# A change to a kernel

A Trainium2 kernel in raw Bass. Each change is traced through the code before it is run; then its result is given, and at the end why.

## The inputs

From the reference program:

~~~python
D_MODEL = 2048
BATCH = 1
SEQ = 512
DEPTH = 1
DEC_BATCH = 8
DEC_SEQ = 1
PAST_LEN = 4096
PAGE_SIZE = 128
D_MIX = D_MODEL
LRU_WIDTH = D_MIX // 2
LRU_HEADS = 8
LRU_BLOCK = LRU_WIDTH // LRU_HEADS
LRU_C = 8.0
CONV_W = 4
GDN_HEADS = 8
GDN_DK = 128
GDN_DV = (D_MIX - LRU_WIDTH) // GDN_HEADS
GDN_QK_WIDTH = GDN_HEADS * GDN_DK
GDN_V_WIDTH = GDN_HEADS * GDN_DV
GDN_CONV_DIM = 2 * GDN_QK_WIDTH + GDN_V_WIDTH
GDN_CHUNK = 64
IN_COLS = 2 * LRU_WIDTH + GDN_CONV_DIM + GDN_V_WIDTH + 2 * GDN_HEADS
N_MEM = 256
XA_HEADS = 4
XA_HEAD_DIM = D_MODEL // XA_HEADS
XA_WIDTH = XA_HEADS * XA_HEAD_DIM
D_FF = -(-8 * D_MODEL // (3 * 256)) * 256
EPS = 1e-6
kernel_name = 'hymba_rglru_gdn_memxattn_decoder_step'
F32 = jnp.float32
~~~

The reference program's inputs, by name, type and shape:

~~~text
x_prompt: float32 [1, 512, 2048]
x_sample: float32 [8, 1, 2048]
mem_prompt: float32 [1, 256, 2048]
state_lru_conv: float32 [1, 8, 3, 1024]
state_lru_h: float32 [1, 8, 1024]
state_gdn_conv: float32 [1, 8, 3, 3072]
state_gdn_S: float32 [1, 8, 8, 128, 128]
cache_mem_k: float32 [1, 8, 256, 4, 512]
cache_mem_v: float32 [1, 8, 256, 4, 512]
norm_mix_pre: float32 [1, 2048]
norm_mix_post: float32 [1, 2048]
w_in: float32 [1, 2048, 6160]
lru_conv_w: float32 [1, 4, 1024]
lru_conv_b: float32 [1, 1024]
lru_gate_x_w: float32 [1, 8, 128, 128]
lru_gate_x_b: float32 [1, 1024]
lru_gate_a_w: float32 [1, 8, 128, 128]
lru_gate_a_b: float32 [1, 1024]
lru_lambda: float32 [1, 1024]
gdn_conv_w: float32 [1, 4, 3072]
gdn_A_log: float32 [1, 8]
gdn_dt_bias: float32 [1, 8]
gdn_norm_w: float32 [1, 128]
w_out: float32 [1, 2048, 2048]
norm_xa_pre: float32 [1, 2048]
norm_xa_post: float32 [1, 2048]
norm_mem: float32 [1, 2048]
xa_wq: float32 [1, 2048, 2048]
xa_wk: float32 [1, 2048, 2048]
xa_wv: float32 [1, 2048, 2048]
xa_wo: float32 [1, 2048, 2048]
norm_ffn_pre: float32 [1, 2048]
norm_ffn_post: float32 [1, 2048]
ffn_w_gate: float32 [1, 2048, 5632]
ffn_w_up: float32 [1, 2048, 5632]
ffn_w_down: float32 [1, 5632, 2048]
~~~

## The kernel

This version passes the check below. Parts that the changes do not touch are left out, as marked.

~~~python
from contextlib import ExitStack
import itertools
import concourse.bass as bass
from concourse import mybir
from concourse.alu_op_type import AluOpType as ALU
ACT = mybir.ActivationFunctionType
AX_X = mybir.AxisListType.X
F32 = mybir.dt.float32
F32R = mybir.dt.float32r
P = 128
EPS = 1e-6
KS = 4
COLS = 256
RAW = 4
SPLIT = 2
class Gemm:
    def __init__(self, name, sources, iters, blocks, slabs, chunks, high, low, memory=False, tokens=None):
        self.tokens = tokens
        self.name, self.sources, self.iters, self.blocks, self.slabs = name, sources, iters, blocks, slabs
        self.chunks, self.high, self.low, self.memory = chunks, high, low, memory
# ... lines 21 to 33 left out
def loop(engine, first, end, body):
    if end - first == 1:
        body(first)
    elif end > first:
        with engine.Fori(first, end) as i:
            body(i)
def build(nc, i, o):
    D = i["w_out"].shape[2]
    SEQ = i["x_prompt"].shape[1]
    B = i["x_sample"].shape[0]
    T = SEQ + B
    HALF = T // 2
    NC = D // P
    W = i["lru_lambda"].shape[1]
    LC = W // P
    H = i["gdn_A_log"].shape[1]
    QKV = i["gdn_conv_w"].shape[2]
    GC = QKV // P
# ... lines 52 to 54 left out
    TT = SEQ // P
# ... lines 56 to 70 left out
    with ExitStack() as ctx:
# ... lines 72 to 94 left out
        def after(name, count):
            return sem(name), IN_SEQUENCE[name][1] + count
# ... lines 97 to 101 left out
        ident = sb("ident", [P, P])
        ones = sb("ones", [P, P])
# ... lines 104 to 108 left out
        CH = NC * T * 4
# ... lines 110 to 115 left out
        XH, XL, H0, H1, M0, W0 = (arena0 + k * CH for k in range(6))
# ... lines 117 to 119 left out
        W0 = M1 + CH
        SLAB = KS * COLS * 4
# ... lines 122 to 148 left out
        qkv = at("qkv", [P, GC * T], F32, H0)
# ... lines 150 to 152 left out
        lru_a = at("lru_a", [P, LC, T], F32, XH + CC * P * 4)
        lru_w = at("lru_w", [P, 2, LC, P], F32, XH + CC * P * 4)
        gate_a = at("gate_a", [P, LC, T], F32, XL)
        gate_x = at("gate_x", [P, LC, T], F32, XL + HT)
        HG = H // 2
        GT = HG * P * 4
        top = [XH]
        def more(name, shape, dt=F32):
            t = at(name, shape, dt, top[0])
            size = 4
            for n in shape[1:]:
# ... lines 164 to 181 stand in the diff
        lower = more("lower", [P, P])
# ... lines 183 to 190 stand in the diff
        head_row = more("head_row", [P, 2 * H, P])
        assert top[0] <= XH + CC * P * 4
        top[0] = CONV
        bg_rows = more("bg_rows", [P, T])
        bg = more("bg", [P, TT + 1, 40])
        SPW = LC + (TT + 1) * H
        sp = [more(f"softplus{k}", [P, SPW]) for k in range(6)]
        row_par = more("row_par", [P, 2, H])
        beta = more("beta", [P, (TT + 1) * H])
        gate = more("gate", [P, (TT + 1) * H])
        gc = more("gc", [P, TT * H])
        egc = more("egc", [P, TT * H])
        begc = more("begc", [P, TT * H])
        dgc = more("dgc", [P, TT * H])
        glast = more("glast", [P, TT * H])
        o_ms = more("o_ms", [P, TT * H])
# ... lines 207 to 212 left out
        top[0] = XH
# ... lines 214 to 227 left out
        top[0] = CONV
# ... lines 229 to 283 left out
        XH_ = i["cache_mem_k"].shape[3]
        DC = D // XH_ // P
        SCALE = float(D // XH_) ** -0.5
# ... lines 287 to 289 left out
        top[0] = H0
# ... lines 291 to 296 left out
        top[0] = CONV
# ... lines 298 to 308 left out
        ps = ctx.enter_context(nc.psum_tensor("ps", [P, 8, 512], F32))
# ... lines 310 to 316 left out
        def wide(w):
            def sources(it, j, s):
                return [(slice(0, 2 * COLS), cols(w, it, j, 2, 0, s * (KS // 2), KS // 2, 2 * COLS))]
            return sources
# ... lines 321 to 325 left out
        SL = NC // KS
# ... lines 327 to 333 left out
        DB = D // COLS
# ... lines 335 to 352 left out
        PARTS = [(0, 8), (8, 20), (28, 16)]
        assert sum(n for _, n in PARTS) == FF and 28 == HS and all(n % KS == 0 for _, n in PARTS)
        UNITS = []
        n = UP
        for p, (c0, cn) in enumerate(PARTS):
# ... lines 358 to 385 left out
        assert [c for n in range(UP, END) for c in SPLITS[n]] == list(range(FF))
# ... lines 387 to 396 left out
        for t, (rows, n, _) in enumerate(row_tiles):
            per = 4 if n == P else NC
            for c in range(0, NC, per):
# ... lines 400 to 403 left out
                turns.append((t, c, per, n, to))
# ... lines 405 to 409 left out
        ROOT_AT = 3 * TT + 1
        SCALE_AT = {ROOT_AT + 1 + 3 * n: MT + n for n in range(TT + 1)}
        assert max(SCALE_AT) < g_wk.iters * g_wk.blocks * g_wk.slabs
# ... lines 413 to 434 stand in the diff
            return next((c for c in range(NC) if p0 + 4 * c // 3 == p), None)
        O_BANK = g_out[0].acc(1) * 4
        def gemm_convolved(engine, split, g, after_block, first, second):
            def body(it, start=False, end=False):
                for j in range(g.blocks):
                    for s in range(SPLIT + (not (start and j == 0)), g.slabs + SPLIT):
                        if s == g.slabs + SPLIT - 1:
# ... lines 442 to 452 left out
        def _(pool):
            pool.memset(ones[:], 1.0).then_inc(sem("consts"), 1)
            pool.memset(ident[:], 0.0).then_inc(sem("consts"), 1)
# ... lines 456 to 459 left out
            for src, dst in (("state_lru_conv", "s_lru_conv"), ("state_gdn_conv", "s_gdn_conv")):
                pool.dma_start(o[dst][0, :, 0:TAPS - 2, :], i[src][0, :, 1:TAPS - 1, :]).then_inc(sem("stored"), 16)
# ... lines 462 to 474 left out
            for c0, cn, p_out, s_out in ((0, W, "p_lru_conv", "s_lru_conv"), (W, QKV, "p_gdn_conv", "s_gdn_conv")):
                pool.dma_start(o[p_out][0, 0], e[0:TAPS - 1, c0:c0 + cn]).then_inc(sem("stored"), 16)
                pool.dma_start(o[s_out][0, :, TAPS - 2, :], e[TAPS - 1:EDGE, c0:c0 + cn]).then_inc(sem("stored"), 16)
            pool.wait_ge(*after("gates", LC))
# ... lines 479 to 481 left out
            pool.memset(upper[:], 1.0).then_inc(sem("masks0"), 1)
            pool.memset(lower[:], 1.0).then_inc(sem("masks0"), 1)
            pool.memset(blocks_mask[:], 0.0).then_inc(sem("masks0"), 1)
            pool.memset(pair_mask[:], 0.0).then_inc(sem("masks0"), 1)
# ... lines 486 to 489 left out
            pool.memset(pair_mask[:, 1:P:2], 0.0).then_inc(sem("masks"), 1)
# ... lines 491 to 494 left out
            for l in range(LEVELS):
                r = 1 << l
                odd = blocks_mask[:, l].rearrange("p (q o r) -> p q o r", o=2, r=r)[:, :, 1, :]
# ... lines 498 to 504 left out
                                   pattern=[[2 * r, n], [0, r]], channel_multiplier=-1).then_inc(sem("masks"), 1)
            pool.tensor_tensor(gy[:], gy[:], lx[:], ALU.mult).then_inc(sem("lru_out"), 1)
# ... lines 507 to 541 stand in the diff
            pool.wait_ge(*after("h_rows", 2))
            pool.dma_start(o["p_lru_h"][0], h_rows[0:1, :]).then_inc(sem("stored"), 16)
# ... lines 544 to 547 left out
            def sum_squares(g, c0, tile):
                def block(it, first=False, end=False):
                    for j in range(g.blocks - end):
                        b = g.block(it, j)
                        v = tile[:].rearrange("p c t -> p (c t)")[:, bass.ds((it * g.blocks + j) * 2 * T, 2 * T)]
# ... lines 553 to 618 left out
        def _(sp):
# ... lines 620 to 647 left out
            sp.wait_ge(sem("turned"), NC // 4)
# ... lines 649 to 675 left out
            def load_down(n):
                p, v, n0, _ = [u for u in UNITS if u[2] <= n][-1]
# ... lines 678 to 721 left out
        def _(act):
            def row_squares(tiles):
                for t in tiles:
                    rows, n, _ = row_tiles[t]
# ... lines 726 to 745 left out
                    act.wait_ge(sem("turned"), k + 1)
# ... lines 747 to 751 left out
            def gemm(g, evacuate, peel=0, final=None):
                last = g.name in (last_gemm.name, g_bg.name)
                taken, rest = evacuate if type(evacuate) is tuple else (None, evacuate)
# ... lines 755 to 803 left out
            def take_convolved(g, func, out, c0):
                def pad(m):
                    def evacuate(it, j):
                        b = acc_ready(g, it, j)
                        chunk = it * (2 * g.blocks) + (2 * j + m)
# ... lines 809 to 824 left out
                def activate(m):
                    def evacuate(it, j):
                        chunk = it * (2 * g.blocks) + (2 * j + m)
# ... lines 828 to 837 left out
            def take(g, func, out):
                def evacuate(it, j):
                    b = acc_ready(g, it, j)
                    for m in range(2):
                        chunk = it * (2 * g.blocks) + (2 * j + m)
# ... lines 843 to 857 left out
            act.activation(beta[:].rearrange("p (n h) -> p n h", h=H), bg[:, :, 0:H], ACT.Sigmoid).then_inc(sem("beta"), 1)
# ... lines 859 to 866 left out
            for c in range(2 * H):
                if c >= 2:
                    act.wait_ge(*after("l2_summed", c - 1))
                act.activation(l2_sq[:, c % 2], qkv[:, c * T:(c + 1) * T], ACT.Square).then_inc(sem("l2_squares"), 1)
# ... lines 871 to 876 left out
            act.activation(gate_a[:], gate_a[:], ACT.Tanh, scale=-0.5).then_inc(sem("lru_tanh"), 1)
# ... lines 878 to 881 left out
            act.activation(s_bg[:, 1], ps[:, 0, BH:2 * BH], ACT.Exp).then_inc(sem("s_bg_wide"), 1)
            act.wait_ge(*after("s_bg_wide", 1))
            act.wait_ge(sem("s_S_loaded"), 16 * B)
            for m in range(BH):
                ins = act.activation(s_S[:, m], s_S[:, m], ACT.Copy, scale=s_bg[:, 1, m:m + 1])
# ... lines 887 to 889 left out
            act.activation(s_t[:], s_t[:], ACT.Sqrt).then_inc(sem("s_root"), 1)
            act.wait_ge(*after("gc_ready", 1))
# ... lines 892 to 921 stand in the diff
            act.activation(o_root[:], o_ms[:], ACT.Sqrt).then_inc(sem("o_root"), 1)
            act.wait_ge(*after("lru_out", 1))
            halves = [(gy, 0), (gy, 1), (z, 0), (z, 1)]
            for g in range(2):
                act.wait_ge(*step("S_done", g, TT - 1))
            for k, (src, part) in enumerate(halves):
                if k >= 2:
                    act.wait_ge(*after("o_done", (k - 1) * H // 2))
                act.activation(x_high[:, 4 * k:4 * k + 4], src[:, part * 4 * T:(part + 1) * 4 * T].rearrange("p (c t) -> p c t", t=T),
                               ACT.Copy).then_inc(sem("mixed_high"), 1)
# ... lines 932 to 940 left out
            def take_branch(g, j):
# ... lines 942 to 946 left out
                act.activation(branch[g][:, 2 * j:2 * j + 2], acc, ACT.Copy).then_inc(sem("acc_taken"), 1)
# ... lines 948 to 998 left out
            def exponentials(h, t):
# ... lines 1000 to 1003 left out
                act.activation(probs[:, t], ps[:, h % 2 * 2 + t // 2, t % 2 * M:(t % 2 + 1) * M], ACT.Exp, bias=stats[:, 0, n:n + 1],
                               scale=SCALE, accum_out=stats[:, 1, n:n + 1]).then_inc(sem("exponentials"), 1)
# ... lines 1006 to 1023 left out
            act.activation(s_probs[0:B * XH_], ps[0:B * XH_, 0, 0:M], ACT.Exp, bias=s_stats[0:B * XH_, 1:2], scale=SCALE,
                           accum_out=s_stats[0:B * XH_, 2:3]).then_inc(sem("s_exp"), 1)
# ... lines 1026 to 1166 left out
        def _(dve):
# ... lines 1168 to 1210 left out
            def gemm(g, evacuate, peel=0):
                last = g.name in (last_gemm.name, g_bg.name)
                taken, rest = evacuate if type(evacuate) is tuple else (None, evacuate)
# ... lines 1214 to 1229 left out
            def convolve(g, c0, w0, wn, bias):
                def half(m):
                    def evacuate(it, j):
                        chunk = it * (2 * g.blocks) + (2 * j + m)
# ... lines 1234 to 1284 left out
            heads = x[:, LC:SPW].rearrange("p (n h) -> p n h", h=H)
# ... lines 1286 to 1333 left out
            def samples_start():
                for k, dst in enumerate((s_q, s_k, s_v)):
                    src = qkv[:].rearrange("p (c t) -> p t c", t=T)[:, SEQ:T, k * H:(k + 1) * H]
# ... lines 1337 to 1388 left out
            for c in range(2 * H):
# ... lines 1390 to 1392 left out
                dve.scalar_tensor_tensor(v, v, P ** -0.5 if c < H else 1.0, ps[:, b:b + 2, 0:HALF], ALU.mult, ALU.mult).then_inc(sem("normed"), 1)
            dve.wait_ge(*after("normed", 2 * H))
            dve.wait_ge(*after("beta", 1))
# ... lines 1396 to 1402 left out
            dve.tensor_tensor(dgc[:], ps[:, 4, TT * H:2 * TT * H], gc[:], ALU.subtract).then_inc(sem("gc_ready"), 1)
            dve.wait_ge(*after("gc_exps", 3))
            dve.wait_ge(*after("beta", 1))
            dve.tensor_tensor(begc[:], beta[:, 0:TT * H], egc[:], ALU.mult).then_inc(sem("gdn_small"), 1)
            for g in range(2):
                ins = dve.memset(S[g][:], 0.0)
# ... lines 1409 to 1413 left out
            dve.wait_ge(*after("S_clear", 1))
            dve.wait_ge(sem("masks"), 3 + LEVELS)
            def wide(t, n, g):
# ... lines 1417 to 1469 stand in the diff
                dve.wait_ge(*after("mixed_high", k + 1))
                if k == 1:
                    dve.wait_ge(sem("stored"), 16 * (6 + 2 + 2))
                dve.tensor_tensor(x_low[:, 4 * k:4 * k + 4], src[:, part * 4 * T:(part + 1) * 4 * T].rearrange("p (c t) -> p c t", t=T),
                                  x_high[:, 4 * k:4 * k + 4].bitcast(F32), ALU.subtract).then_inc(sem("mixed_low"), 1)
            for s in range(SPLIT):
                split_low(g_out[0], 0, s)
            for g in range(2):
                dve.wait_ge(*step("o_taken", g, TT - 1))
            dve.tensor_scalar(o_ms[:], o_ms[:], 1.0 / P, EPS, ALU.mult, ALU.add).then_inc(sem("o_ms"), 1)
# ... lines 1480 to 1758 left out
            def scale(u):
# ... lines 1760 to 1834 left out
        def _(pe):
# ... lines 1836 to 1844 left out
                    ins.then_inc(sem("turned"), 1)
# ... lines 1846 to 1938 left out
            pe.matmul(ps[:, 1, 0:BH], ones[:], s_t[:], start=True, stop=True).then_inc(sem("s_qk_ready"), 1)
# ... lines 1940 to 1946 left out
            pe.transpose(ps[0:BH, 6, P:2 * P], s_k[:], ident[:]).then_inc(sem("s_rows_ready"), 1)
            pe.wait_ge(*after("s_o_squares", 1))
            pe.matmul(ps[:, 5, 0:BH], ones[:], s_t[:], start=True, stop=True).then_inc(sem("s_o_summed"), 1)
# ... lines 1950 to 1957 left out
            pe.wait_ge(sem("masks"), 3 + LEVELS)
            pe.matmul(ps[:, 4, 0:TT * H], upper[:], gate[:, 0:TT * H], start=True, stop=True)
            pe.matmul(ps[:, 4, TT * H:2 * TT * H], ones[:], gate[:, 0:TT * H], start=True, stop=True).then_inc(sem("gc_summed"), 1)
            hx = lx[:].rearrange("p (c t) -> p c t", t=T)
            for k in range(2):
                for q in range(4):
                    ins = pe.transpose(ps[0:B + 1, 6 + k, q * P:(q + 1) * P], hx[:, 4 * k + q, SEQ - 1:T], ident[:])
                ins.then_inc(sem("h_turned"), 1)
            pe.wait_ge(*after("gdn_small", 1))
# ... lines 1967 to 2062 stand in the diff
            for h in range(H):
                pe.wait_ge(*after("o_normed", h + 1))
                if h >= 4:
                    pe.wait_ge(*after("o_done", h - 3))
                for n in range(TT):
                    c = (2 * H + h) * T + n * P
                    ins = pe.transpose(ps[:, O_BANK + h % 4, n * P:(n + 1) * P], qkv[:, c:c + P], ident[:])
                ins.then_inc(sem("o_turned"), 1)
            def group_summed(acc, bank, g, name):
# ... lines 2072 to 2083 left out
            def slab(g, p, ready=None):
                c0 = p % SL * KS
# ... lines 2086 to 2125 left out
            pe.wait_ge(sem("k_rows"), 16)
# ... lines 2127 to 2147 left out
            pe.wait_ge(sem("v_rows"), 16)
# ... lines 2149 to 2194 left out
            bank = g_o.acc(DB - 2) * 4
# ... lines 2196 to 2203 left out
            def products(n0, tiles, n, first=False):
                for s, k in enumerate(tiles):
# ... lines 2206 to 2210 left out
                    for j, (bank, (w, x)) in itertools.product(range(2 if first else 1), enumerate(PRODUCTS)):
# ... lines 2212 to 2220 left out
                        for half in ((j,) if first else range(2)):
                            kp = 2 * s + half
                            high, low = weight(w_hi[k], w, half), weight(w_lo[k], w, half)
# ... lines 2224 to 2234 left out
            def down_unit(p, w, n0, b, fresh=False):
                c0, cn = PARTS[p]
# ... lines 2237 to 2279 left out
def kernel(**inputs):
# ... lines 2281 to 2286 left out
    lc, lh, gc = (inputs[n].shape for n in ("state_lru_conv", "state_lru_h", "state_gdn_conv"))
# ... lines 2288 to 2296 left out
    ins = {n: nc.dram_tensor(f"in_{n}", a.shape, mb.dt.from_np(a.dtype), kind="ExternalInput").ap()
           for n, a in ((n, arrays[f"in_{n}"]) for n in inputs)}
# ... lines 2299 to 2302 left out
~~~

## The check

Each version is built for the chip and then run in the instruction-level simulator with its race detector on. The run must end, and the outputs must be finite and agree with the reference within bounds. A version can fail by a data race, a semaphore race, a deadlock, NaN or inf, wrong values, a read of memory that it has not written, or a refusal by the build. The simulator fills memory that was never written with NaN and refuses most reads of bytes that still belong to an earlier tile.

## Change 1, to the kernel above

~~~diff
--- before.py
+++ after.py
@@ -164,18 +164,13 @@
                 size *= n
             top[0] += (size + 31) // 32 * 32
             return t
-        half_t = [more(f"half_t{g}", [P, HG, P]) for g in range(2)]
-        vb = [more(f"vb{g}", [P, HG, P]) for g in range(2)]
-        kdec = [more(f"kdec{g}", [P, HG, P]) for g in range(2)]
-        kbg = [more(f"kbg{g}", [P, HG, P]) for g in range(2)]
-        grow = [more(f"grow{g}", [P, HG, P]) for g in range(2)]
-        inner = [more(f"inner{g}", [P, HG, P]) for g in range(2)]
-        qk = [more(f"qk{g}", [P, HG, P]) for g in range(2)]
-        inv_t = [more(f"inv_t{g}", [P, HG, P]) for g in range(2)]
-        keys = [more(f"keys{g}", [P, HG, P]) for g in range(2)]
-        values = [more(f"values{g}", [P, HG, P]) for g in range(2)]
-        inv = [more(f"inv{g}", [P, HG, P]) for g in range(2)]
-        S = [more(f"S{g}", [P, HG, P]) for g in range(2)]
+        def tiles(name):
+            return [more(f"{name}{g}", [P, HG, P]) for g in range(2)]
+        half_t, inv_t, inv = (tiles(n) for n in ("half_t", "inv_t", "inv"))
+        vb, kdec, kbg, grow, inner, qk = ([tiles(f"{n}_even")] for n in ("vb", "kdec", "kbg", "grow", "inner", "qk"))
+        for t, n in ((vb, "vb"), (kdec, "kdec")):
+            t.append(tiles(f"{n}_odd"))
+        S = tiles("S")
         LEVELS = 7
         blocks_mask = more("blocks_mask", [P, LEVELS, P])
         upper = more("upper", [P, P])
@@ -183,8 +178,14 @@
         pair_mask = more("pair_mask", [P, P])
         o_squares = more("o_squares", [P, 2, HG * P])
         h_rows = more("h_rows", [P, LC * P])
-        rest = XL + CH - top[0]
         assert top[0] <= XL + CH
+        top[0] = M0
+        for t, n in ((kbg, "kbg"), (grow, "grow"), (inner, "inner"), (qk, "qk")):
+            t.append(tiles(f"{n}_odd"))
+        assert top[0] <= M0 + LC * T * 4
+        top[0] = W0 + (RAW + 2 * SPLIT) * SLAB
+        gate_wide, decay = tiles("gate_wide"), tiles("decay")
+        assert top[0] <= nc.sbuf_usable_end
         top[0] = XH
         l2_sq = more("l2_sq", [P, 2, T])
         l2_root = more("l2_root", [P, T])
@@ -413,22 +414,34 @@
         x_order = [*range(TT // 2, TT), *range(TT // 2), TT]
         assert NC * M * 4 == TT // 2 * D * 4
         levels = range(LEVELS)
-        STEPS = {
-            "tensor": ["grow_ready", "k_turned", "kk_ready", "qk_ready", "v_turned"]
-            + ["half_ready0"] + [f"{n}{l}" for l in levels[1:] for n in ("half_ready", "inv_t_ready", "inv_ready") if (n, l) != ("inv_ready", LEVELS - 1)]
-            + ["wt_ready", "v_new_ready", "o_ready", "S_ready"],
-            "vector": ["differ", "differences", "k_rows", "v_rows", "inner", "qk"]
-            + ["half0", "inv_t0", "pairs", "inv0"]
-            + [f"{n}{l}" for l in levels[1:] for n in ("half", "inv_t", "inv") if (n, l) != ("inv", LEVELS - 1)] + ["S_done"],
-            "scalar": ["grow", "decays", "wt", "v_new", "o_taken"],
-            "pool": ["keys", "values", "gate_wide", "inner_low", "inner_beta", "qk_mask", "q_scaled"],
-        }
-        ENGINE_OF = {n: e for e, names in STEPS.items() for n in names}
+        BESIDE = {"tensor": {1: "grow_ready", 2: "kk_ready", 4: "k_turned", 5: "qk_ready", 6: "v_turned"},
+                  "vector": {1: "differ", 2: "distance", 3: "inner", 5: "qk"},
+                  "scalar": {1: "grow", 2: "decay", 4: "k_rows", 6: "v_rows"}}
+        LEVEL = {"tensor": (["half_ready"], ["inv_ready"], ["inv_t_ready"]), "vector": (["half"], [], ["inv_t"]), "scalar": ([], ["inv"], [])}
+        FIRST = {"tensor": ["half_ready0"], "vector": ["half0", "inv_t0"], "scalar": []}
+        STATE = {"tensor": (["wt_ready", "v_new_ready"], ["o_ready", "S_ready"]), "vector": ([], ["S_done"]), "scalar": (["wt", "v_new", "o_taken"], [])}
+        REST = {"tensor": [], "vector": ["pairs", "inv0"], "scalar": []}
+        def in_order(e):
+            out = [(k, 0) for k in [*BESIDE[e].values(), *FIRST[e], *REST[e]]]
+            for n in range(TT):
+                more_chunks = n + 1 < TT
+                for l in levels[1:]:
+                    ahead, turned, behind = LEVEL[e]
+                    out += [(f"{k}{l}", n) for k in ahead + (turned if l >= 2 else [])]
+                    out += [(BESIDE[e][l], n + 1)] if more_chunks and l in BESIDE[e] else []
+                    out += [(f"{k}{l}", n) for k in behind]
+                out += [(k, n) for k in STATE[e][0]] + [(k, n + 1) for k in FIRST[e] if more_chunks]
+                out += [(k, n) for k in STATE[e][1]] + [(k, n + 1) for k in REST[e] if more_chunks]
+            return out
+        COUNT = {e: {k: c + 1 for c, k in enumerate(in_order(e))} for e in BESIDE}
+        COUNT["pool"] = {(k, n): n * 5 + c + 1 for n in range(TT) for c, k in enumerate(("gate_wide", "low_beta", "inner_low", "qk_mask", "q_scaled"))}
+        ENGINE_OF = {k: e for e, counts in COUNT.items() for k, _ in counts}
         def chunk_sem(name, g):
             return sem(f"chunk_{ENGINE_OF[name]}{g}")
         def step(name, g, n):
-            names = STEPS[ENGINE_OF[name]]
-            return chunk_sem(name, g), n * len(names) + (names.index(name) + 1)
+            return chunk_sem(name, g), COUNT[ENGINE_OF[name]][name, n]
+        def column(c, n):
+            return qkv[:, c * T + n * P:c * T + (n + 1) * P]
         SLABS = DB * SL
         TURN0 = SLABS - XT
         def piece(p, p0):
@@ -507,35 +520,29 @@
             pool.wait_ge(sem("masks"), 3 + LEVELS)
             pool.wait_ge(*after("lru_scanned", 1))
             pool.wait_ge(*after("normed", 2 * H))
-            def chunk(n):
-                later = type(n) is not int
-                for g in range(2):
-                    for dst, c0, name, used in ((keys, H, "keys", "qk_ready"), (values, 2 * H, "values", "v_turned")):
-                        if later:
-                            pool.wait_ge(*step(used, g, n - 1))
-                        src = qkv[:].rearrange("p (c t) -> p c t", t=T)[:, c0 + g * HG:c0 + (g + 1) * HG, bass.ds(n * P, P)]
-                        pool.tensor_copy(dst[g][:], src).then_inc(chunk_sem(name, g), 1)
-                for g in range(2):
-                    heads = bass.ds(n * H + g * HG, HG)
-                    gw = gate[:, heads].rearrange("p (h a) -> p h a", a=1).to_broadcast([P, HG, P])
-                    up = upper[:].rearrange("p (a j) -> p a j", a=1).to_broadcast([P, HG, P])
-                    if later:
-                        pool.wait_ge(*step(f"inv_t_ready{LEVELS - 1}", g, n - 1))
-                    pool.tensor_tensor(inv[g][:], gw, up, ALU.mult).then_inc(chunk_sem("gate_wide", g), 1)
-                for g in range(2):
-                    heads = bass.ds(n * H + g * HG, HG)
-                    low = lower[:].rearrange("p (a j) -> p a j", a=1).to_broadcast([P, HG, P])
-                    up = upper[:].rearrange("p (a j) -> p a j", a=1).to_broadcast([P, HG, P])
-                    bw = beta[:, heads].rearrange("p (h a) -> p h a", a=1).to_broadcast([P, HG, P])
-                    pool.wait_ge(*step("decays", g, n))
-                    pool.tensor_tensor(inner[g][:], inner[g][:], low, ALU.mult).then_inc(chunk_sem("inner_low", g), 1)
-                    pool.wait_ge(*step("inner_low", g, n))
-                    pool.tensor_tensor(inner[g][:], inner[g][:], bw, ALU.mult).then_inc(chunk_sem("inner_beta", g), 1)
-                    pool.tensor_tensor(qk[g][:], qk[g][:], up, ALU.mult).then_inc(chunk_sem("qk_mask", g), 1)
-                    q = qkv[:].rearrange("p (c t) -> p c t", t=T)[:, g * HG:(g + 1) * HG, bass.ds(n * P, P)]
-                    pool.tensor_tensor(grow[g][:], grow[g][:], q, ALU.mult).then_inc(chunk_sem("q_scaled", g), 1)
-            chunk(0)
-            loop(pool, 1, TT, chunk)
+            def per_head(t, n, g):
+                return t[:, n * H + g * HG:n * H + (g + 1) * HG].rearrange("p (h a) -> p h a", a=1).to_broadcast([P, HG, P])
+            up, low = (t[:].rearrange("p (a j) -> p a j", a=1).to_broadcast([P, HG, P]) for t in (upper, lower))
+            for n in range(TT):
+                for g in range(2):
+                    if n:
+                        pool.wait_ge(*step("grow_ready", g, n - 1))
+                    pool.tensor_tensor(gate_wide[g][:], per_head(gate, n, g), up, ALU.mult).then_inc(chunk_sem("gate_wide", g), 1)
+                for g in range(2):
+                    if n >= 2:
+                        pool.wait_ge(*step("half_ready6", g, n - 2))
+                    pool.tensor_tensor(inner[n % 2][g][:], per_head(beta, n, g), low, ALU.mult).then_inc(chunk_sem("low_beta", g), 1)
+                for g in range(2):
+                    pool.wait_ge(*step("decay", g, n))
+                    pool.wait_ge(*step("low_beta", g, n))
+                    pool.tensor_tensor(inner[n % 2][g][:], inner[n % 2][g][:], decay[g][:], ALU.mult).then_inc(chunk_sem("inner_low", g), 1)
+                for g in range(2):
+                    if n >= 2:
+                        pool.wait_ge(*step("o_ready", g, n - 2))
+                    pool.tensor_tensor(qk[n % 2][g][:], decay[g][:], up, ALU.mult).then_inc(chunk_sem("qk_mask", g), 1)
+                for g in range(2):
+                    q = qkv[:].rearrange("p (c t) -> p c t", t=T)[:, g * HG:(g + 1) * HG, n * P:(n + 1) * P]
+                    pool.tensor_tensor(grow[n % 2][g][:], grow[n % 2][g][:], q, ALU.mult).then_inc(chunk_sem("q_scaled", g), 1)
             for g in range(2):
                 pool.wait_ge(*step("S_done", g, TT - 1))
                 pool.dma_start(o["p_gdn_S"][0, 0, g * HG:(g + 1) * HG].rearrange("h k v -> k h v"), S[g][:]).then_inc(sem("stored"), 16)
@@ -892,30 +899,73 @@
             act.activation(egc[:], gc[:], ACT.Exp).then_inc(sem("gc_exps"), 1)
             act.activation(glast[:], glast[:], ACT.Exp).then_inc(sem("gc_exps"), 1)
             act.activation(dgc[:], dgc[:], ACT.Exp).then_inc(sem("gc_exps"), 1)
-            def chunk(n):
+            def bank(k):
+                return ps[:, k, :].rearrange("p (h j) -> p h j", h=HG)
+            def by_head(dst, k, scale, n, g):
+                for h in range(HG):
+                    m = n * H + g * HG + h
+                    ins = act.activation(dst[g][:, h], ps[:, k, h * P:(h + 1) * P], ACT.Copy, scale=scale[:, m:m + 1])
+                return ins
+            def grow_taken(n):
                 for g in range(2):
                     act.wait_ge(*step("grow_ready", g, n))
-                    act.activation(grow[g][:], ps[:, 4 * g, :].rearrange("p (h j) -> p h j", h=HG), ACT.Exp).then_inc(chunk_sem("grow", g), 1)
-                    act.wait_ge(*step("differences", g, n))
-                    act.activation(inner[g][:], inner[g][:], ACT.Exp, scale=-1.0)
-                    act.activation(qk[g][:], qk[g][:], ACT.Exp).then_inc(chunk_sem("decays", g), 1)
+                    if n >= 2:
+                        act.wait_ge(*step("o_ready", g, n - 2))
+                    act.activation(grow[n % 2][g][:], bank(4 * g + 3), ACT.Exp).then_inc(chunk_sem("grow", g), 1)
+            def decays(n):
+                for g in range(2):
+                    act.wait_ge(*step("distance", g, n))
+                    act.activation(decay[g][:], decay[g][:], ACT.Exp, scale=-1.0).then_inc(chunk_sem("decay", g), 1)
+            def k_rows(n):
+                for g in range(2):
+                    act.wait_ge(*step("k_turned", g, n))
+                    if n >= 2:
+                        act.wait_ge(*step("S_ready", g, n - 2))
+                    by_head(kbg[n % 2], 4 * g + 3, begc, n, g)
+                    by_head(kdec[n % 2], 4 * g + 3, dgc, n, g).then_inc(chunk_sem("k_rows", g), 1)
+            def v_rows(n):
+                for g in range(2):
+                    act.wait_ge(*step("v_turned", g, n))
+                    by_head(vb[n % 2], 4 * g + 3, beta, n, g).then_inc(chunk_sem("v_rows", g), 1)
+            def solved(n):
+                for l in levels[1:]:
+                    if l >= 2:
+                        for g in range(2):
+                            act.wait_ge(*step(f"inv_ready{l}", g, n))
+                            act.activation(inv[g][:], bank(4 * g + 2), ACT.Copy).then_inc(chunk_sem(f"inv{l}", g), 1)
+                    if n + 1 < TT:
+                        if l == 1:
+                            grow_taken(n + 1)
+                        if l == 2:
+                            decays(n + 1)
+                        if l == 4:
+                            k_rows(n + 1)
+                        if l == 6:
+                            v_rows(n + 1)
+            def state(n):
                 for g in range(2):
                     act.wait_ge(*step("wt_ready", g, n))
-                    act.activation(kbg[g][:], ps[:, 4 * g + 3, :].rearrange("p (h j) -> p h j", h=HG), ACT.Copy, scale=-1.0).then_inc(chunk_sem("wt", g), 1)
+                    act.activation(kbg[n % 2][g][:], bank(4 * g + 2), ACT.Copy, scale=-1.0).then_inc(chunk_sem("wt", g), 1)
                 for g in range(2):
                     act.wait_ge(*step("v_new_ready", g, n))
-                    act.activation(vb[g][:], ps[:, 4 * g, :].rearrange("p (h j) -> p h j", h=HG), ACT.Copy).then_inc(chunk_sem("v_new", g), 1)
+                    act.activation(vb[n % 2][g][:], bank(4 * g), ACT.Copy).then_inc(chunk_sem("v_new", g), 1)
                 for g in range(2):
                     act.wait_ge(*step("o_ready", g, n))
-                    dst = qkv[:].rearrange("p (c t) -> p c t", t=T)[:, 2 * H + g * HG:2 * H + (g + 1) * HG, bass.ds(n * P, P)]
-                    if type(n) is not int:
+                    if n:
                         act.wait_ge(*step("o_taken", g, n - 1))
                     for h in range(HG):
+                        m = (g * HG + h) * TT + n
                         act.activation(o_squares[:, g, h * P:(h + 1) * P], ps[:, 4 * g + 1, h * P:(h + 1) * P], ACT.Square,
-                                       accum_out=o_ms[:, bass.ds((g * HG + h) * TT + n, 1)])
-                    act.activation(dst, ps[:, 4 * g + 1, :].rearrange("p (h j) -> p h j", h=HG), ACT.Copy).then_inc(chunk_sem("o_taken", g), 1)
-            chunk(0)
-            loop(act, 1, TT, chunk)
+                                       accum_out=o_ms[:, m:m + 1])
+                    dst = qkv[:].rearrange("p (c t) -> p c t", t=T)[:, 2 * H + g * HG:2 * H + (g + 1) * HG, n * P:(n + 1) * P]
+                    act.activation(dst, bank(4 * g + 1), ACT.Copy).then_inc(chunk_sem("o_taken", g), 1)
+            grow_taken(0)
+            decays(0)
+            k_rows(0)
+            v_rows(0)
+            for n in range(TT):
+                solved(n)
+                state(n)
             for s in range(SPLIT):
                 split_high(g_out[0], 0, s)
             act.wait_ge(*after("o_ms", 1))
@@ -1417,53 +1467,78 @@
                 return t[:, bass.ds(n * H + g * HG, HG)].rearrange("p (h a) -> p h a", a=1).to_broadcast([P, HG, P])
             def bank(k):
                 return ps[:, k, :].rearrange("p (h j) -> p h j", h=HG)
-            def chunk(n):
+            eye = ident[:].rearrange("p (a j) -> p a j", a=1).to_broadcast([P, HG, P])
+            mask = [blocks_mask[:, l].rearrange("p (a j) -> p a j", a=1).to_broadcast([P, HG, P]) for l in levels]
+            pairs = pair_mask[:].rearrange("p (a j) -> p a j", a=1).to_broadcast([P, HG, P])
+            def differ(n):
                 for g in range(2):
                     dve.wait_ge(*step("grow", g, n))
-                    dve.tensor_tensor(inv_t[g][:], bank(4 * g), wide(gc, n, g), ALU.subtract).then_inc(chunk_sem("differ", g), 1)
+                    if n:
+                        dve.wait_ge(*step("qk_mask", g, n - 1))
+                    dve.tensor_tensor(decay[g][:], bank(4 * g + 3), wide(gc, n, g), ALU.subtract).then_inc(chunk_sem("differ", g), 1)
+            def distance(n):
+                for g in range(2):
                     dve.wait_ge(*step("differ", g, n))
-                    dve.tensor_scalar(inner[g][:], inv_t[g][:], 0.0, None, ALU.max)
-                    dve.tensor_scalar(qk[g][:], inv_t[g][:], 0.0, None, ALU.min).then_inc(chunk_sem("differences", g), 1)
-                for g in range(2):
-                    dve.wait_ge(*step("k_turned", g, n))
-                    dve.tensor_tensor(kbg[g][:], bank(4 * g + 3), wide(begc, n, g), ALU.mult)
-                    dve.tensor_tensor(kdec[g][:], bank(4 * g + 3), wide(dgc, n, g), ALU.mult).then_inc(chunk_sem("k_rows", g), 1)
-                    dve.wait_ge(*step("v_turned", g, n))
-                    dve.tensor_tensor(vb[g][:], bank(4 * g), wide(beta, n, g), ALU.mult).then_inc(chunk_sem("v_rows", g), 1)
+                    dve.scalar_tensor_tensor(decay[g][:], decay[g][:], -1.0, decay[g][:], ALU.mult, ALU.max).then_inc(chunk_sem("distance", g), 1)
+            def inner_of(n):
                 for g in range(2):
                     dve.wait_ge(*step("kk_ready", g, n))
-                    dve.wait_ge(*step("inner_beta", g, n))
-                    dve.tensor_tensor(inner[g][:], bank(4 * g + 1), inner[g][:], ALU.mult).then_inc(chunk_sem("inner", g), 1)
+                    dve.wait_ge(*step("inner_low", g, n))
+                    dve.tensor_tensor(inner[n % 2][g][:], bank(4 * g + 3), inner[n % 2][g][:], ALU.mult).then_inc(chunk_sem("inner", g), 1)
+            def qk_of(n):
+                for g in range(2):
                     dve.wait_ge(*step("qk_ready", g, n))
                     dve.wait_ge(*step("qk_mask", g, n))
-                    dve.tensor_tensor(qk[g][:], bank(4 * g + 2), qk[g][:], ALU.mult).then_inc(chunk_sem("qk", g), 1)
-                eye = ident[:].rearrange("p (a j) -> p a j", a=1).to_broadcast([P, HG, P])
-                for l in range(LEVELS):
-                    mask = blocks_mask[:, l].rearrange("p (a j) -> p a j", a=1).to_broadcast([P, HG, P])
+                    dve.tensor_tensor(qk[n % 2][g][:], bank(4 * g + 3), qk[n % 2][g][:], ALU.mult).then_inc(chunk_sem("qk", g), 1)
+            def first_level(n):
+                for g in range(2):
+                    dve.wait_ge(*step("half_ready0", g, n))
+                    dve.tensor_tensor(half_t[g][:], bank(4 * g + 3), mask[0], ALU.mult).then_inc(chunk_sem("half0", g), 1)
+                    dve.wait_ge(*step("half0", g, n))
+                    dve.tensor_tensor(inv_t[g][:], half_t[g][:], eye, ALU.add).then_inc(chunk_sem("inv_t0", g), 1)
+            def first_inverse(n):
+                for g in range(2):
+                    dve.wait_ge(*step("inner", g, n))
+                    dve.tensor_tensor(inv[g][:], inner[n % 2][g][:], pairs, ALU.mult).then_inc(chunk_sem("pairs", g), 1)
+                    dve.wait_ge(*step("pairs", g, n))
+                    dve.tensor_tensor(inv[g][:], inv[g][:], eye, ALU.add).then_inc(chunk_sem("inv0", g), 1)
+            def solved(n):
+                for l in levels[1:]:
                     for g in range(2):
                         dve.wait_ge(*step(f"half_ready{l}", g, n))
-                        dve.tensor_tensor(half_t[g][:], bank(4 * g), mask, ALU.mult).then_inc(chunk_sem(f"half{l}", g), 1)
+                        dve.tensor_tensor(half_t[g][:], bank(4 * g), mask[l], ALU.mult).then_inc(chunk_sem(f"half{l}", g), 1)
+                    if n + 1 < TT:
+                        if l == 1:
+                            differ(n + 1)
+                        if l == 2:
+                            distance(n + 1)
+                        if l == 3:
+                            inner_of(n + 1)
+                        if l == 5:
+                            qk_of(n + 1)
                     for g in range(2):
-                        if l == 0:
-                            dve.wait_ge(*step("half0", g, n))
-                            dve.tensor_tensor(inv_t[g][:], half_t[g][:], eye, ALU.add).then_inc(chunk_sem("inv_t0", g), 1)
-                            pairs = pair_mask[:].rearrange("p (a j) -> p a j", a=1).to_broadcast([P, HG, P])
-                            dve.tensor_tensor(inv[g][:], inner[g][:], pairs, ALU.mult).then_inc(chunk_sem("pairs", g), 1)
-                            dve.wait_ge(*step("pairs", g, n))
-                            dve.tensor_tensor(inv[g][:], inv[g][:], eye, ALU.add).then_inc(chunk_sem("inv0", g), 1)
-                            continue
                         dve.wait_ge(*step(f"inv_t_ready{l}", g, n))
                         dve.tensor_tensor(inv_t[g][:], bank(4 * g + 1), inv_t[g][:], ALU.add).then_inc(chunk_sem(f"inv_t{l}", g), 1)
-                        if l < LEVELS - 1:
-                            dve.wait_ge(*step(f"inv_ready{l}", g, n))
-                            dve.tensor_tensor(inv[g][:], bank(4 * g + 2), inv[g][:], ALU.add).then_inc(chunk_sem(f"inv{l}", g), 1)
+            def state(n):
                 for g in range(2):
                     dve.wait_ge(*step("S_ready", g, n))
                     for h in range(HG):
-                        ins = dve.scalar_tensor_tensor(S[g][:, h], S[g][:, h], glast[:, bass.ds(n * H + (g * HG + h), 1)],
-                                                       ps[:, 4 * g + 2, h * P:(h + 1) * P], ALU.mult, ALU.add)
+                        m = n * H + g * HG + h
+                        ins = dve.scalar_tensor_tensor(S[g][:, h], S[g][:, h], glast[:, m:m + 1], ps[:, 4 * g + 2, h * P:(h + 1) * P], ALU.mult, ALU.add)
                     ins.then_inc(chunk_sem("S_done", g), 1)
-            loop(dve, 0, TT, chunk)
+            differ(0)
+            distance(0)
+            inner_of(0)
+            qk_of(0)
+            first_level(0)
+            first_inverse(0)
+            for n in range(TT):
+                solved(n)
+                if n + 1 < TT:
+                    first_level(n + 1)
+                state(n)
+                if n + 1 < TT:
+                    first_inverse(n + 1)
             halves = [(gy, 0), (gy, 1), (z, 0), (z, 1)]
             def mixed_low(k):
                 src, part = halves[k]
@@ -1967,96 +2042,117 @@
             pe.wait_ge(*after("S_clear", 1))
             pe.wait_ge(sem("s_S_new"), BH // 4)
             pe.wait_ge(*after("h_rows", 2))
+            pe.wait_ge(*after("normed", 2 * H))
             def heads(g):
                 return ((h, slice(h * P, (h + 1) * P)) for h in range(HG))
-            def chunk(n):
-                later = type(n) is not int
-                for g in range(2):
-                    b = 4 * g
-                    if later:
-                        pe.wait_ge(*step("v_new", g, n - 1))
+            def grow_of(n):
+                for g in range(2):
                     pe.wait_ge(*step("gate_wide", g, n))
-                    pe.matmul(ps[:, b, :], ones[:], inv[g][:], start=True, stop=True).then_inc(chunk_sem("grow_ready", g), 1)
-                    pe.wait_ge(*step("keys", g, n))
-                    if later:
-                        pe.wait_ge(*step("wt", g, n - 1))
+                    if n:
+                        pe.wait_ge(*step("half0", g, n - 1))
+                    pe.matmul(ps[:, 4 * g + 3, :], ones[:], gate_wide[g][:], start=True, stop=True).then_inc(chunk_sem("grow_ready", g), 1)
+            def kk_of(n):
+                for g in range(2):
+                    pe.wait_ge(*step("grow", g, n))
+                    pe.wait_ge(*step("differ", g, n))
                     for h, c in heads(g):
-                        ins = pe.transpose(ps[:, b + 3, c], keys[g][:, h], ident[:])
+                        k = column(H + g * HG + h, n)
+                        ins = pe.matmul(ps[:, 4 * g + 3, c], k, k, start=True, stop=True)
+                    ins.then_inc(chunk_sem("kk_ready", g), 1)
+            def k_turn(n):
+                for g in range(2):
+                    pe.wait_ge(*step("inner", g, n))
+                    for h, c in heads(g):
+                        ins = pe.transpose(ps[:, 4 * g + 3, c], column(H + g * HG + h, n), ident[:])
                     ins.then_inc(chunk_sem("k_turned", g), 1)
-                    if later:
-                        pe.wait_ge(*step("o_taken", g, n - 1))
-                    for h, c in heads(g):
-                        ins = pe.matmul(ps[:, b + 1, c], keys[g][:, h], keys[g][:, h], start=True, stop=True)
-                    ins.then_inc(chunk_sem("kk_ready", g), 1)
-                    if later:
-                        pe.wait_ge(*step("S_done", g, n - 1))
-                    for h, c in heads(g):
-                        q = qkv[:, bass.ds(n * P + (g * HG + h) * T, P)]
-                        ins = pe.matmul(ps[:, b + 2, c], keys[g][:, h], q, start=True, stop=True)
-                    ins.then_inc(chunk_sem("qk_ready", g), 1)
-                for g in range(2):
-                    b = 4 * g
-                    pe.wait_ge(*step("values", g, n))
-                    pe.wait_ge(*step("differences", g, n))
-                    pe.wait_ge(*step("grow", g, n))
-                    for h, c in heads(g):
-                        ins = pe.transpose(ps[:, b, c], values[g][:, h], ident[:])
-                    ins.then_inc(chunk_sem("v_turned", g), 1)
-                for l in range(LEVELS):
-                    for g in range(2):
-                        b = 4 * g
-                        if l == 0:
-                            pe.wait_ge(*step("v_rows", g, n))
-                            pe.wait_ge(*step("inner", g, n))
-                        else:
-                            pe.wait_ge(*step(f"inv_t{l - 1}", g, n))
-                        for h, c in heads(g):
-                            ins = pe.matmul(ps[:, b, c], inner[g][:, h], inv_t[g][:, h] if l else ident[:], start=True, stop=True)
-                        ins.then_inc(chunk_sem(f"half_ready{l}", g), 1)
-                    for g in range(2):
-                        if l == 0:
-                            continue
-                        b = 4 * g
-                        pe.wait_ge(*step(f"inv{l - 1}", g, n))
-                        pe.wait_ge(*step(f"half{l}", g, n))
-                        for h, c in heads(g):
-                            ins = pe.matmul(ps[:, b + 1, c], inv[g][:, h], half_t[g][:, h], start=True, stop=True)
-                        ins.then_inc(chunk_sem(f"inv_t_ready{l}", g), 1)
-                        if l < LEVELS - 1:
-                            if l == 1:
-                                pe.wait_ge(*step("qk", g, n))
-                            for h, c in heads(g):
-                                ins = pe.matmul(ps[:, b + 2, c], half_t[g][:, h], inv[g][:, h], start=True, stop=True)
-                            ins.then_inc(chunk_sem(f"inv_ready{l}", g), 1)
-                for g in range(2):
-                    b = 4 * g
-                    pe.wait_ge(*step(f"inv_t{LEVELS - 1}", g, n))
+            def qk_of(n):
+                for g in range(2):
                     pe.wait_ge(*step("k_rows", g, n))
                     for h, c in heads(g):
-                        ins = pe.matmul(ps[:, b + 3, c], kbg[g][:, h], inv_t[g][:, h], start=True, stop=True)
+                        ins = pe.matmul(ps[:, 4 * g + 3, c], column(H + g * HG + h, n), column(g * HG + h, n), start=True, stop=True)
+                    ins.then_inc(chunk_sem("qk_ready", g), 1)
+            def v_turn(n):
+                for g in range(2):
+                    pe.wait_ge(*step("qk", g, n))
+                    for h, c in heads(g):
+                        ins = pe.transpose(ps[:, 4 * g + 3, c], column(2 * H + g * HG + h, n), ident[:])
+                    ins.then_inc(chunk_sem("v_turned", g), 1)
+            def first_level(n):
+                for g in range(2):
+                    pe.wait_ge(*step("v_rows", g, n))
+                    for h, c in heads(g):
+                        ins = pe.transpose(ps[:, 4 * g + 3, c], inner[n % 2][g][:, h], ident[:])
+                    ins.then_inc(chunk_sem("half_ready0", g), 1)
+            def solved(n):
+                for l in levels[1:]:
+                    for g in range(2):
+                        pe.wait_ge(*step(f"inv_t{l - 1}", g, n))
+                        if l == 1 and n:
+                            pe.wait_ge(*step("v_new", g, n - 1))
+                        for h, c in heads(g):
+                            ins = pe.matmul(ps[:, 4 * g, c], inner[n % 2][g][:, h], inv_t[g][:, h], start=True, stop=True)
+                        ins.then_inc(chunk_sem(f"half_ready{l}", g), 1)
+                        if l >= 2:
+                            if l >= 3:
+                                pe.wait_ge(*step(f"inv{l - 1}", g, n))
+                            elif n:
+                                pe.wait_ge(*step("S_done", g, n - 1))
+                            for h, c in heads(g):
+                                ins = pe.transpose(ps[:, 4 * g + 2, c], inv_t[g][:, h], ident[:])
+                            ins.then_inc(chunk_sem(f"inv_ready{l}", g), 1)
+                    if n + 1 < TT:
+                        if l == 1:
+                            grow_of(n + 1)
+                        if l == 2:
+                            kk_of(n + 1)
+                        if l == 4:
+                            k_turn(n + 1)
+                        if l == 5:
+                            qk_of(n + 1)
+                        if l == 6:
+                            v_turn(n + 1)
+                    for g in range(2):
+                        pe.wait_ge(*step(f"half{l}", g, n))
+                        pe.wait_ge(*step(f"inv{l if l >= 2 else 0}", g, n))
+                        if l == 1 and n:
+                            pe.wait_ge(*step("o_taken", g, n - 1))
+                        for h, c in heads(g):
+                            ins = pe.matmul(ps[:, 4 * g + 1, c], inv[g][:, h], half_t[g][:, h], start=True, stop=True)
+                        ins.then_inc(chunk_sem(f"inv_t_ready{l}", g), 1)
+            def state(n):
+                for g in range(2):
+                    pe.wait_ge(*step(f"inv_t{LEVELS - 1}", g, n))
+                    for h, c in heads(g):
+                        ins = pe.matmul(ps[:, 4 * g + 2, c], kbg[n % 2][g][:, h], inv_t[g][:, h], start=True, stop=True)
                     ins.then_inc(chunk_sem("wt_ready", g), 1)
                 for g in range(2):
-                    b = 4 * g
                     pe.wait_ge(*step("wt", g, n))
-                    if later:
-                        pe.wait_ge(*step("S_done", g, n - 1))
                     for h, c in heads(g):
-                        pe.matmul(ps[:, b, c], inv_t[g][:, h], vb[g][:, h], start=True, stop=False)
-                        ins = pe.matmul(ps[:, b, c], kbg[g][:, h], S[g][:, h], start=False, stop=True)
+                        pe.matmul(ps[:, 4 * g, c], inv_t[g][:, h], vb[n % 2][g][:, h], start=True, stop=False)
+                        ins = pe.matmul(ps[:, 4 * g, c], kbg[n % 2][g][:, h], S[g][:, h], start=False, stop=True)
                     ins.then_inc(chunk_sem("v_new_ready", g), 1)
-                for g in range(2):
-                    b = 4 * g
+                if n + 1 < TT:
+                    first_level(n + 1)
+                for g in range(2):
                     pe.wait_ge(*step("v_new", g, n))
                     pe.wait_ge(*step("q_scaled", g, n))
+                    pe.wait_ge(*step("qk", g, n))
                     for h, c in heads(g):
-                        pe.matmul(ps[:, b + 1, c], grow[g][:, h], S[g][:, h], start=True, stop=False)
-                        ins = pe.matmul(ps[:, b + 1, c], qk[g][:, h], vb[g][:, h], start=False, stop=True)
+                        pe.matmul(ps[:, 4 * g + 1, c], grow[n % 2][g][:, h], S[g][:, h], start=True, stop=False)
+                        ins = pe.matmul(ps[:, 4 * g + 1, c], qk[n % 2][g][:, h], vb[n % 2][g][:, h], start=False, stop=True)
                     ins.then_inc(chunk_sem("o_ready", g), 1)
                     for h, c in heads(g):
-                        ins = pe.matmul(ps[:, b + 2, c], kdec[g][:, h], vb[g][:, h], start=True, stop=True)
+                        ins = pe.matmul(ps[:, 4 * g + 2, c], kdec[n % 2][g][:, h], vb[n % 2][g][:, h], start=True, stop=True)
                     ins.then_inc(chunk_sem("S_ready", g), 1)
-            chunk(0)
-            loop(pe, 1, TT, chunk)
+            grow_of(0)
+            kk_of(0)
+            k_turn(0)
+            qk_of(0)
+            v_turn(0)
+            first_level(0)
+            for n in range(TT):
+                solved(n)
+                state(n)
             for g in range(2):
                 pe.wait_ge(*step("S_done", g, TT - 1))
                 pe.wait_ge(*step("o_taken", g, TT - 1))
~~~

### Trace

1. Hunks in order.
 - Layout: `keys` and `values` go. `half_t`, `inv_t`, `inv`, `S` stay single. `vb`, `kdec`, `kbg`, `grow`, `inner`, `qk` become even/odd. Odd `kbg`, `grow`, `inner`, `qk` sit at M0; `gate_wide` and `decay` sit past the weight ring. `rest` is deleted.
 - Counts: `STEPS` becomes `COUNT` from `in_order`; `column` is new.
 - Pool: five steps per chunk, unrolled.
 - Activation: takes row scaling and `inv` copies.
 - Vector: `differ`, `distance`, `inner_of`, `qk_of` of chunk n+1 run inside the levels of n.
 - PE: bank 4g+3 serves all preparation; 4g, 4g+1, 4g+2 serve levels and state; a `normed` wait is added.

2. Sizes. With H=8, HG=4, a tile is 4·128·4 = 2048 B and a pair is 4096 B. The old list had 12 pairs. The new one has 3 + 6 + 2 + 1 = 12, so `S` stays at offset 45056 and `blocks_mask` at 49152. Odd tiles at M0 take 16384 B against LC·T·4 = 8·520·4 = 16640, so that assert holds. `gate_wide` and `decay` need 8192 B past eight slabs. The lines defining M1, CONV and arena0 are left out, so the total against `nc.sbuf_usable_end` cannot be formed.

3. Do the counts match the issue order?
 - PE prologue: grow_ready, kk_ready, k_turned, qk_ready, v_turned, half_ready0 = 1..6. `BESIDE` has the same order. Chunk 0, l=1: half_ready1=7, grow_ready(1)=8, inv_t_ready1=9. l=2: half_ready2=10, inv_ready2=11, kk_ready(1)=12, inv_t_ready2=13. The code issues exactly these per g. State: wt_ready, v_new_ready, half_ready0(n+1), o_ready, S_ready, as in `STATE` and `FIRST`.
 - Vector: differ 1, distance 2, inner 3, qk 4, half0 5, inv_t0 6, pairs 7, inv0 8; then half1 9, differ(1) 10, inv_t1 11. After the levels: half0, inv_t0, S_done, pairs, inv0, as coded.
 - Activation: grow, decay, k_rows, v_rows = 1..4; grow(1)=5; inv2=6, decay(1)=7; after inv6, v_rows(1), then wt, v_new, o_taken. It agrees.
 - Pool: all five increments per g come in tuple order, n·5+c+1. For n=3, `more_chunks` is false and every engine drops its preparation. Each semaphore has one incrementing engine.

4. Can the new order deadlock? Chunk 0, l=1: `grow_of(1)` needs gate_wide(1), for which Pool must finish chunk 0. That needs only decay(0), made in the prologue. ACT takes grow(1), then Vector's `differ(1)`, which also needs qk_mask(0). At l=2 PE issues inv_ready2 before `kk_of(1)`, so ACT gets inv2, then decay(1). Pool gives inner_low(1), Vector inner(1) at l=3; l=4 k_turned and k_rows; l=5 qk; l=6 v_turned and v_rows. Middle trip n=1: Pool's low_beta(2) needs half_ready6(0), and qk_mask(2) and grow(2) need o_ready(0), all past. Last trip: preparations absent. No cycle.

5. Bank 4g+3: is every reader finished before the next write? grow is read by ACT, then by `differ`, which waits on `grow`; `kk_of` waits for both. inner gates `k_turn`, k_rows gates `qk_of`, qk gates `v_turn`, v_rows gates `first_level`, half0(n-1) gates `grow_of(n)`. No two engines read the bank together.

6. Other banks. 4g: half writes wait inv_t{l-1}, behind half{l-1} on Vector; at l=1 v_new(n-1) is waited. 4g+1: o_taken(n-1) at l=1. 4g+2: inv_ready2 waits S_done(n-1), later levels inv{l-1}; wt_ready follows the inv6 wait, S_ready follows wt. On entry, `gdn_small` covers bank 4, `h_rows` covers 6 and 7, `normed` is explicit. Some sample readers are in left-out lines; `s_S_new` is still waited.

7. Single-buffer tiles. Does `first_level(n+1)` on Vector overwrite `inv_t` while PE reads it for v_new? It waits half_ready0(n+1), issued after v_new_ready(n) of both groups; the Trainium skill's TensorE page says matmuls complete in program order. `half_t` and `inv`: last reader inv_t_ready6, waited by Vector's inv_t6. ACT's inv2 copy waits inv_ready2, after inv_t_ready1 read `inv`. `decay`: `differ(n)` waits qk_mask(n-1), after inner_low. `gate_wide` waits grow_ready(n-1). `S`: its update waits S_ready(n), after o_ready read it, and v_new(n) is behind S_done(n-1).

8. Double-buffered tiles. `grow(2)` and `qk_mask(2)` wait o_ready(0), which itself waited q_scaled(0) and qk(0). `inner(2)` waits half_ready6(0); the Vector read in `first_inverse(0)` precedes inv0(0), which PE waited. k_rows(2) waits S_ready(0), covering kbg, kdec and, later on ACT, vb. `q_scaled` has no direct `grow` wait, but decay came through `differ`, which waited grow.

9. Reads moved earlier. Pool's low_beta(0) now reads `beta` before any decay. Pool waited `normed` 2H; ACT issues beta before the l2 squares, and normalisation consumes them. ACT is strict FIFO, so beta is written. ACT reading its own `dgc` as scale: gc_exps 3 gates `gdn_small`, which gates PE, which gates k_turned, so that read-after-write passes through a semaphore. begc goes the same way.

10. Same-engine hazards. Vector's distance waits differ, inv_t0 waits half0, inv0 waits pairs. Its inv_t{l} rereads `inv_t`, but inv_t_ready{l} follows PE's wait on inv_t{l-1}. Pool's inner_low waits low_beta.

11. Values. d = gc_j − gc_p. Formerly exp(−max(d,0)) went under `lower` and exp(min(d,0)) under `upper`; with decaying gates both are exp(−|d|), which max(−d, d) then scale −1 gives. The transpose of `inner` equals the old product with `ident`. `inv{l}` is now the transpose of inv_t{l-1}, exactly the old inv{l-1}; level 1 uses inv0. Signs of wt unchanged. Operands: GpSimd touches no PSUM, each Vector op takes one PSUM tensor, and ACT takes [P,1] scales.

12. Overlays. inner_even at offset 28672 lies where `lru_a` was (16384..33024 if CC is 32); Pool waited `lru_scanned`. The M0 occupant is in left-out lines. The assert bounds it to one LC·T tile; of gy, lx and z, only `lx` is dead by then, after `lru_out` on Pool and `h_rows` on PE. The first odd write, low_beta(1), comes after Pool's decay(0) wait, which descends from grow_ready(0), behind `h_rows`. At the end, x_high follows S_done of both groups, and `S` keeps its place for the `stored` wait.

13. Weighing. Counts, banks and buffers all close. The riskiest new access is the early `inv_t` overwrite for chunk n+1, closed by `dve.wait_ge(*step("half_ready0", g, n))`. What remains is the unseen space past the ring and the occupant of M0, neither shown faulty. The forecast is a pass.

Verdict before the run: it passes the check (chance of passing: 83 in 100).

### Result

The version passed the check. It also gave the right result on a Trainium2 chip.

## Why change 1 passed

A near version failed with a data race:

~~~text
PsumBankConflict: PSUM bank conflict (core 0): Activation READ(ps) and the earlier DVE READ(ps) both use PSUM bank 3, partitions 0-31, and nothing orders them: the earlier instruction is DVE instruction #465 and engine Activation is only synchronized with DVE instructions through #464.
Prior Instruction I-6218 : DVE TensorTensor wait:S[chunk_tensor0]>=1 out=[dt.float32@decay0_120_set:[[512, 128], [1, 512]]] in=[dt.float32@ps_set+1536:[[4096, 128], [1, 512]], dt.float32@gc_136_set:[[32, 128], [1, 4], [0, 128]]] op=AluOpType.subtract  update:S[chunk_vector0]++1
[cut]
~~~

From that version to this one:

~~~diff
--- before.py
+++ after.py
@@ -167,8 +167,9 @@
         def tiles(name):
             return [more(f"{name}{g}", [P, HG, P]) for g in range(2)]
-        half_t, inv_t, inv, S = (tiles(n) for n in ("half_t", "inv_t", "inv", "S"))
+        half_t, inv_t, inv = (tiles(n) for n in ("half_t", "inv_t", "inv"))
         vb, kdec, kbg, grow, inner, qk = ([tiles(f"{n}_even")] for n in ("vb", "kdec", "kbg", "grow", "inner", "qk"))
         for t, n in ((vb, "vb"), (kdec, "kdec")):
             t.append(tiles(f"{n}_odd"))
+        S = tiles("S")
         LEVELS = 7
         blocks_mask = more("blocks_mask", [P, LEVELS, P])
@@ -1472,5 +1473,5 @@
             def differ(n):
                 for g in range(2):
-                    dve.wait_ge(*step("grow_ready", g, n))
+                    dve.wait_ge(*step("grow", g, n))
                     if n:
                         dve.wait_ge(*step("qk_mask", g, n - 1))
~~~

The easiest place to break is bank 4g+3, which now carries every preparation product and is read by both Activation and Vector. After `grow_ready`, Activation takes the exponential of the bank in `grow_taken`, and Vector subtracts `gc` from the same bank in `differ`. Two reads are enough to fault. The Trainium skill's PSUM page says two engines on one bank and quadrant at once collide, reads against reads included.

The passing version orders them with `dve.wait_ge(*step("grow", g, n))`, since `grow` is incremented by that Activation read. `kk_of` then waits for both `grow` and `differ`. `inner`, `k_rows`, `qk`, `v_rows` and `half0` hand the bank on.

The near version had `dve.wait_ge(*step("grow_ready", g, n))`. Its message shows this: the Vector subtract waits `S[chunk_tensor0]>=1`, reads `ps_set+1536` (bank 3, so g = 0), writes `decay0` and increments `chunk_vector0`. That is `differ(0)`, #465. Activation was synchronized with Vector only through #464. The message does not print the Activation instruction; it is likely the `grow` exponential of chunk 0. The old kernel used bank 4g for this pair and ordered it with the same `grow` wait.

The trace in hindsight. The forecast was right. Step 5 decided it: "grow is read by ACT, then by `differ`, which waits on `grow`". The near version's message confirms that this wait carries weight. The counts in step 3, the offsets in steps 2 and 12 and the chains in steps 6 to 8 recount correctly.

Step 12 claims more than the code fixes in "The first odd write, low_beta(1)": Activation's `grow(1)` also writes an odd M0 tile. It waits for `grow_ready(1)`, which needs `gate_wide(1)`, `half0(0)` and the work that PE issues before it, but not `low_beta(1)`, so nothing fixes which is first; both come after `h_rows`.

Step 12 also guessed at M0's occupant, and step 2 left the space total open, both on left-out lines. The build settles the space; the checked run met no fault at M0.

To carry over. When several products are moved onto one PSUM bank, check that every pair of engines touching it is ordered, two readers included; a wait on the producer alone does not order its two consumers.
